# A change to a kernel

A Trainium2 kernel in Tile. Each change is traced through the code before it is run; then its result is given, and at the end why.

## The inputs

From the reference program:

~~~python
D_MODEL = 1024
BATCH = 1
SEQ = 256
DEPTH = 2
N_MIXERS = 2
N_POOL_LAYERS = (DEPTH + 1) // 2
N_MOBA_LAYERS = DEPTH // 2
POOL_WINDOWS = (2, 4, 8, 16)
N_POOL_GROUPS = len(POOL_WINDOWS)
POOL_GROUP = D_MODEL // N_POOL_GROUPS
HEAD_DIM = 64
N_HEADS = D_MODEL // HEAD_DIM
MOBA_BLOCK = 256
MOBA_TOPK = 3
Q_CHUNK = 128
NUM_BUCKETS = 32
MAX_DISTANCE = 1024
D_FF = 4 * D_MODEL
EPS = 1e-6
DEPTH_2 = 1
N_META = 16
GDN_HEADS = D_MODEL // 256
GDN_DK = 128
GDN_DV = 128
FOX_HEADS = D_MODEL // 128
FOX_DH = 64
D_MIX = GDN_HEADS * GDN_DV + FOX_HEADS * FOX_DH
CONV_K = 4
CHUNK = 64
BLOCK_Q = 128
D_FF_2 = -(-8 * D_MODEL // (3 * 256)) * 256
MASK_VALUE = -1e30
GDN_QKV = 2 * GDN_HEADS * GDN_DK + GDN_HEADS * GDN_DV
IN_SIZES = (GDN_HEADS * GDN_DK, GDN_HEADS * GDN_DK, GDN_HEADS * GDN_DV, GDN_HEADS * GDN_DV,
            GDN_HEADS, GDN_HEADS,
            FOX_HEADS * FOX_DH, FOX_HEADS * FOX_DH, FOX_HEADS * FOX_DH, FOX_HEADS)
D_IN = sum(IN_SIZES)
def setup_inputs(seed=0):
    out = dict(first_inputs(seed))
    for name, value in second_inputs(seed + 1).items():
        if name != "x":
            out[name + "_2"] = value
    return out
def setup_inputs(seed=0):
    import zlib
    import numpy as np
    out = dict(_drawn_inputs(seed))
    spreads = {}
    factors = {'norm_mix': 6.763,
     'norm_mlp': 3.533,
     'pool_scale': 3.283,
     'attn_norm_w_2': 3.532,
     'gdn_norm_w_2': 22.208,
     'ffn_norm_w_2': 12.621,
     'final_norm_w_2': 23.117,
     'fgate_b_2': 2.99}
    for name, (base, spread) in spreads.items():
        noise = np.random.default_rng([zlib.crc32(name.encode()), seed]).standard_normal(out[name].shape)
        drawn = base * np.exp(spread * noise) if base else spread * noise
        out[name] = __import__('jax').numpy.asarray(drawn.astype(out[name].dtype))
    for name, factor in factors.items():
        out[name] = (out[name] * factor).astype(out[name].dtype)
    return out
~~~

## The kernel

This version passes the check below. Parts that the changes do not touch are left out, as marked.

~~~python
import numpy as np
import concourse.bacc as bacc
import concourse.bass as bass
import concourse.tile as tile
from concourse import mybir
from concourse.bass_utils import run_bass_kernel_spmd
F32 = mybir.dt.float32
F32R = mybir.dt.float32r
I32 = mybir.dt.int32
AF = mybir.ActivationFunctionType
ALU = mybir.AluOpType
P = 128
D = 1024
KT = D // P
S = 256
NMETA = 16
# ... lines 17 to 21 left out
PADW = 16
NH = 16
GH = 4
FH = 8
PIECE = 1024
# ... lines 27 to 34 stand in the diff
H_P = 2.8
H_L = 2.0
H_T = 6.5
H_V = 2.0
H_TL = 5.0
DELAY = 3
C_FEAT = 0.6
# ... lines 42 to 45 left out
NUP = 2
# ... lines 47 to 63 left out
def shape_constants():
    bd = np.zeros((P, B_N), np.float32)
# ... lines 66 to 72 left out
        same = (i[:, None] // (2 * m)) == (i[None, :] // (2 * m))
# ... lines 74 to 76 left out
    mk[:, M_FMASK + T2 - P:M_FMASK + T2] = np.where(i[None, :] <= i[:, None], 0.0, NEG)
    own = (i[:, None] == i[None, :]).astype(np.float32)
    for g, w in enumerate(POOL_WINDOWS):
        back = i[None, :] - i[:, None]
        near = (back >= 0) & (back < w)
# ... lines 82 to 88 stand in the diff
        bd[:, B_PREV + g * PADW:B_PREV + (g + 1) * PADW] = ((back + P < w) * np.float32(1.0 / w))[:, :PADW]
    bucket = np.zeros(S, np.int64)
    for b, s in enumerate(T5_STARTS):
        bucket[s:] = b
    onehot = np.zeros((32, 384), np.float32)
    onehot[bucket[255 - np.arange(S)], np.arange(S)] = 1.0
    return np.eye(P, dtype=np.float32), bd, mk, onehot, pooled1
V_NMIX0, V_NMLP0, V_NMIX1, V_NMLP1, V_ATT, V_FFN, V_C = 0, 1, 2, 3, 4, 5, 6
V_B = 7
V_BG, V_POOL = 15, 16
def interleave(main, filler, ratio=None):
    owed = 0.0
    for r in main:
        owed += r if ratio is None else ratio
# ... lines 103 to 105 left out
    for _ in filler:
        pass
def filled(main, filler):
# ... lines 109 to 111 left out
        while owed > 0:
            owed -= next(filler, owed)
    for _ in filler:
        pass
def costing(gen, cost):
# ... lines 117 to 127 stand in the diff
        after = {n: [] for n in ops}
        for n, o in ops.items():
            for k in o[2]:
                after[k].append(n)
        def to_end(n):
            if n not in way:
                way[n] = ops[n][1] + max([to_end(k) for k in after[n]], default=0.0)
            return way[n]
        loads = [n for n, o in ops.items() if o[0] == "dma"]
# ... lines 137 to 159 stand in the diff
    from contextlib import ExitStack
    ctx = ExitStack()
    with ctx:
        const = ctx.enter_context(tc.tile_pool(name="const", bufs=1))
        wraw = ctx.enter_context(tc.tile_pool(name="wraw", bufs=3))
        wsp = ctx.enter_context(tc.tile_pool(name="wsp", bufs=5))
        big = ctx.enter_context(tc.tile_pool(name="big", bufs=9))
        work = ctx.enter_context(tc.tile_pool(name="work", bufs=2))
        pacc = ctx.enter_context(tc.tile_pool(name="pacc", bufs=4, space=bass.MemoryType.PSUM))
        pmm = ctx.enter_context(tc.tile_pool(name="pmm", bufs=2, space=bass.MemoryType.PSUM))
        ptp = ctx.enter_context(tc.tile_pool(name="ptp", bufs=2, space=bass.MemoryType.PSUM))
        dram = ctx.enter_context(tc.tile_pool(name="dram", bufs=1, space=bass.MemoryType.DRAM))
        def acc_tile(name):
            return pacc.tile([P, 512], F32, tag="acc", name=name)
        def mm_tile(name):
            return pmm.tile([P, 512], F32, tag="mm", name=name)
        def tp_tile(name):
            return ptp.tile([P, 512], F32, tag="tp", name=name)
        def big_tile(name, dt=F32, cols=2176):
            return big.tile([P, cols], dt, tag="big", name=name)
        def raw_piece(src, name):
            cols = src.shape[1]
            r = wraw.tile([P, 2048], F32, tag="raw", name=name)
            sp.dma_start(r[:, :cols], src)
# ... lines 184 to 194 left out
        class Chunk:
            def __init__(self, src, name, raw=None, spare=0, inmraw=0):
                self.src, self.name, self.spare, self.inmraw = src, name, spare, inmraw
                self.pieces = {}
                self.raw = {}
                if raw is not None:
                    sp.dma_start(raw[2], src)
                    self.raw[0] = raw[2]
# ... lines 203 to 207 left out
            def load(self, c0):
                if c0 not in self.raw:
                    n = min(2048, self.src.shape[1] - c0)
                    self.raw[c0] = raw_piece(self.src[:, c0:c0 + n], f"{self.name}_r{c0}")
            def piece_hi(self, i):
                c0 = i // 2 * 2048
                self.load(c0)
                r = self.raw[c0][:, i % 2 * PIECE:(i % 2 + 1) * PIECE]
                if i < self.spare or i < self.inmraw:
                    if i < self.inmraw:
                        both = p1.tile([P, 2048], F32R, tag="mraw", name=f"{self.name}_m{i}", bufs=2)
# ... lines 219 to 225 left out
                with later():
                    act.activation(hi, r, AF.Copy)
            def piece_lo(self, i):
                hi, lo = self.pieces[i]
                r = self.raw[i // 2 * 2048][:, i % 2 * PIECE:(i % 2 + 1) * PIECE]
# ... lines 231 to 236 left out
        def split_chunk(src, name, spare=0):
            return Chunk(src, name, spare=spare)
        def mm3(ps, l, r, first, last):
            pe.matmul(ps, l[0], r[0], start=first, stop=False)
            pe.matmul(ps, l[0], r[1], start=False, stop=False)
# ... lines 242 to 253 stand in the diff
            return vecs[:, v * KT:(v + 1) * KT]
        class InOrder:
            def __init__(self, pe):
                self.pe, self.last = pe, None
            def go(self, f, a, k):
                with ExitStack() as st:
                    if self.last is not None:
# ... lines 261 to 263 left out
            def matmul(self, *a, **k):
                self.go(self.pe.matmul, a, k)
            def transpose(self, *a, **k):
                self.go(self.pe.transpose, a, k)
        def rsqrt_col(v, n, name, rows=P):
# ... lines 269 to 271 left out
            y, h, t = y[:rows], h[:rows], t[:rows]
            vec.tensor_scalar(y.bitcast(I32), v.bitcast(I32), -0.5, RSQRT_MAGIC, ALU.mult, ALU.add)
            vec.tensor_scalar(h, v, -0.5, None, ALU.mult)
            for _ in range(3):
# ... lines 276 to 282 left out
        def square_sum(src, ss, n, name, rows=P):
            sq = work.tile([P, 512], F32, tag="sq", name=f"{name}_sq{n}", bufs=1)
            act.activation(sq[:rows], src, AF.Square, accum_out=ss[:rows, n:n + 1])
        def ss_tile(name):
            return work.tile([P, 2], F32, tag="ss", name=f"{name}_ss", bufs=4)
        def row_rstd(ss, name, rows=P):
# ... lines 289 to 291 left out
        def normed(xs, ss, name, rows=P):
            y = row_rstd(ss, name, rows)
            xn = big_tile(f"{name}_xn")[:rows, :D]
# ... lines 295 to 298 left out
        def sums_of(xs, name, rows=P):
            ss = ss_tile(name)
# ... lines 301 to 303 left out
        def transposed_h(xn, scale, shift, hi, lo, c0, name, rows=P):
            for g in range(2):
                tp = tp_tile(f"{name}_tp{g}")
# ... lines 307 to 310 left out
        def pair_scaled(tp, scale, shift, kt, name, rows=P, eng=act):
            hf = work.tile([P, T2 + 4], F32, tag="prob", name=f"{name}_hf{kt}", bufs=4)[:, :T2]
            hf = hf[:, :2 * P].rearrange("p (k n) -> p k n", k=2)[:, :, :rows]
            for k in range(2):
                o, src = hf[:, k], tp[:, (kt + k) % 4 * P:(kt + k) % 4 * P + rows]
                col = slice(kt + k, kt + k + 1)
# ... lines 317 to 323 left out
        def pair_split(hf, hi, lo, c0, kt, rows=P):
# ... lines 325 to 328 left out
        def modulated_group(tp, scale, shift, hi, lo, c0, g, name, rows=P):
# ... lines 330 to 337 left out
        p1 = p1ctx.enter_context(tc.tile_pool(name="p1", bufs=1))
        def t2k(name, bufs=T2K):
            return p1.tile([P, 512], F32, tag="t2k", name=name, bufs=bufs)
        crow = p1.tile([P, D], F32, name="crow")
        cact = const.tile([P, KT], F32, name="cact")
        c32 = t2k("c32")[:, :KT * 32].rearrange("p (k n) -> p k n", k=KT)
# ... lines 344 to 346 left out
        modcol = [const.tile([P, 4 * KT], F32, name=f"modcol{i}") for i in range(2)]
        gates = {}
        COL_OF = {0: 0, 1: 1, 3: 2, 4: 3}
        def gate_tile(i, j):
            if (i, j) not in gates:
                gates[i, j] = p1.tile([P, D], F32, tag="gate", name=f"gate{i}{j}", bufs=2)
# ... lines 353 to 356 left out
        def bias_of(i, s, kt):
            b0 = (V_B + i * 4 + COL_OF[s]) * KT + kt
            return vecs[:, b0:b0 + 1]
        def column(i, s, kt, w):
            dst = column_of(i, s, kt)
            vec.tensor_tensor_reduce(out=w, in0=w, in1=crow, scale=1.0, scalar=bias_of(i, s, kt), op0=ALU.mult,
                                     op1=ALU.add, accum_out=dst)
            if s in (1, 4):
                nv = (V_NMIX0, V_NMLP0, V_NMIX1, V_NMLP1)[2 * i + (s == 4)] * KT + kt
                vec.scalar_tensor_tensor(dst, dst, 1.0, vecs[:, nv:nv + 1], ALU.add, ALU.mult)
# ... lines 367 to 369 left out
                r = p1.tile([P, 2048], F32, tag="mraw", name=f"wmc{i}{pair}{kt}", bufs=2)
# ... lines 371 to 380 left out
                    r = p1.tile([P, 2048], F32, tag="mraw", name=f"wmg{i}{j}{hf}{q}", bufs=2)
# ... lines 382 to 422 left out
        def boundary(ac, gate, scale, shift, h, c0, name, final=None, ahead=None):
            with tc.manual_schedule(engines=VA | {mybir.EngineType.PE} if ahead else VA):
                ss = [ss_tile(f"{name}{t}") for t in range(2)]
                sq = [ss_tile(f"{name}q{t}") for t in range(2)] if final is not None else ss
                src = [x[:, t] for t in range(2)]
                if final is not None:
                    src = [big_tile(f"{name}_q{t}")[:, :D] for t in range(2)]
                xn = [big_tile(f"{name}_xn{t}")[:, :D] for t in range(2)]
# ... lines 431 to 442 left out
                def normalize(t):
# ... lines 444 to 464 left out
                def split(hf, t, kt):
# ... lines 466 to 483 left out
                if ahead:
# ... lines 485 to 513 left out
                    w.piece_lo(3)
                    normalize(1)
                    for kt in range(0, KT, 2):
                        split(scaled(1, kt), 1, kt)
                    set_fences()
                    return h
                normalize(0)
                add(1, 0)
                split(scaled(0, 0), 0, 0)
# ... lines 523 to 526 left out
                split(hf1, 0, 2)
                hf = scaled(0, 4)
                hf2 = scaled(0, 6)
                split(hf, 0, 4)
                normalize(1)
                split(hf2, 0, 6)
                for kt in range(0, KT, 2):
                    split(scaled(1, kt), 1, kt)
            set_fences()
            return h
        inorder = tc.manual_schedule(engines={mybir.EngineType.SP, mybir.EngineType.DVE, mybir.EngineType.Activation,
# ... lines 538 to 544 stand in the diff
                return [wsp.tile([P, PIECE], F32, tag=f"w{g}", name=f"{name}{g}") for g in ("hi", "lo")]
            pl, n = {"raw": (wraw, 3), "mraw": (p1, 2)}[where]
            r = pl.tile([P, 2048], F32, tag=where, name=name, bufs=n)
            return [r[:, :PIECE], r[:, PIECE:]]
        def first_load(where, srcs, name):
            rr = first_tile(where, name)
            for r, src in zip(rr, srcs):
                sp.dma_start(r, src)
            return rr
        def pair_rstd(ss, name):
            v = work.tile([P, 2], F32, tag="ssv2", name=f"{name}_v", bufs=2)
            for t in range(2):
                vec.tensor_scalar(v[:, t:t + 1], ss[t][:, 0:1], ss[t][:, 1:2], D * EPS, ALU.add, ALU.add)
# ... lines 558 to 612 stand in the diff
        y = pair_rstd(ss, "n0")
        xn0 = [big_tile(f"n0{t}")[:, :D] for t in range(2)]
        for t in range(2):
            vec.tensor_scalar(xn0[t], x[:, t], y[:, t:t + 1], None, ALU.mult)
        pks = [(mm_tile, tp_tile)[g % 2](f"pk{g}").rearrange("p (k n) -> p k n", k=2) for g in range(4)]
        def windows(g):
# ... lines 619 to 621 left out
        phl = phi, plo = hl_tiles("pool", S)
        hfs = {}
        def pool_scaled(kt):
            hf = hfs[kt] = work.tile([P, T2 + 4], F32, tag="prob", name=f"pool_hf{kt}", bufs=4)[:, :S]
            act.activation(hf, pks[kt // 2][:, kt % 2], AF.Copy, scale=modcol[0][:, KT + kt:KT + kt + 1])
        def pool_shifted(kt):
            g = kt // 2
            vec.scalar_tensor_tensor(hfs[kt], ones1[g // 2][:, g % 2 * S:(g % 2 + 1) * S], modcol[0][:, kt:kt + 1], hfs[kt],
                                     ALU.mult, ALU.add)
        def to_hi(hl, kt):
            act.activation(hl[0][:, kt], hfs[kt], AF.Copy)
# ... lines 633 to 640 stand in the diff
            ps = pouts[g] = acc_tile(f"pool{g}").rearrange("p (k n) -> p k n", k=2)
            for k2 in range(2):
                for k in range(2):
                    kt = 2 * g + k
                    mm3(ps[:, k2], wp(kt * 256 + k2 * P, P), (phi[:, kt], plo[:, kt]), k == 0, k == 1)
        gate = const.tile([P, KT], F32, name="gate0")
# ... lines 647 to 656 stand in the diff
        def by_token(kt):
            if kt % 4 == 0:
                for t in range(2):
                    xadd[t, kt // 4] = (mm_tile, tp_tile)[t](f"xadd{t}{kt // 4}")
            for t in range(2):
# ... lines 662 to 669 stand in the diff
        def norm_factors():
            ys.append(pair_rstd(ss, "mlp0n"))
        def normalize(t, eng):
            if t not in xn:
                xn[t] = big_tile(f"mlp0_xn{t}")[:, :D]
            if eng is vec:
                vec.tensor_scalar(xn[t][:, :512], x[:, t, :512], ys[0][:, t:t + 1], None, ALU.mult)
            else:
                act.activation(xn[t][:, 512:], x[:, t, 512:], AF.Copy, scale=ys[0][:, t:t + 1])
        def by_feature(kt):
            if kt % 2 == 0:
                pl = (mm_tile, tp_tile)[kt // 2 % 2]
                xnT[kt // 2] = pl(f"mlp0_tp{kt // 2}").rearrange("p (k n) -> p k n", k=2)
            for t in range(2):
                pe.transpose(xnT[kt // 2][:, kt % 2, t * P:(t + 1) * P], xn[t][:, kt * P:(kt + 1) * P], ident)
        mlp0_h = hl_tiles("mlp0", S)
        wus = [Chunk(a["w_up00"][c], f"wu0{c}", spare=(0, 4)[c]) for c in range(NUP)]
        ups = {}
        def mlp_scaled(kt):
            hfs[kt] = work.tile([P, T2 + 4], F32, tag="prob", name=f"mlp0_hf{kt}", bufs=4)[:, :S]
            act.activation(hfs[kt], xnT[kt // 2][:, kt % 2], AF.Identity,
                           bias=modcol[0][:, 2 * KT + kt:2 * KT + kt + 1], scale=modcol[0][:, 3 * KT + kt:3 * KT + kt + 1])
        def up_first_chunk(c, kt):
            for t in range(2):
                if kt == 0:
# ... lines 695 to 790 stand in the diff
        set_fences()
        pending = gate_units(0, 1) + pair_units(1, 0) + gate_units(1, 0) + pair_units(1, 1) + gate_units(1, 1)
        ride_after = []
        def ride(left):
            if len(pending) > left:
                with later(), tc.issue_after(ride_after[0]) if ride_after else ExitStack():
                    pending.pop(0)()
        def hl(pair, kt, cols):
            return pair[0][:, kt, cols], pair[1][:, kt, cols]
        def ws_steps(w, h, ft, ps, c0=0, n=S, grain=4):
            for kt in range(KT):
                mm3(ps, w(ft * PIECE + kt * P, P), hl(h, kt, slice(c0, c0 + n)), kt == 0, kt == KT - 1)
                if (kt + 1) % grain == 0:
                    yield
        def weights_stationary(w, h, ft, ps, c0=0, n=S):
            for _ in ws_steps(w, h, ft, ps, c0, n):
                pass
        def tm_steps(w, h, tok0, m, ps):
            for kt in range(KT):
                mm3(ps, hl(h, kt, slice(tok0, tok0 + m)), w(kt * 512, 512), kt == 0, kt == KT - 1)
                if kt % 2:
                    yield
        def token_major(w, h, tok0, m, ps):
            for _ in tm_steps(w, h, tok0, m, ps):
                pass
        def split_to(dst_hi, dst_lo, src):
            act.activation(dst_hi, src, AF.Copy)
            vec.tensor_tensor(dst_lo, src, dst_hi.bitcast(F32), ALU.subtract)
        def rows_steps(nchunk, chunk, aT, name, before_last, tiles=None, hold=False):
# ... lines 820 to 859 left out
        def mlp(i, h, w0, wn, at, ahead=None):
            def act2(src, name):
# ... lines 862 to 864 left out
                sq = t2k(f"{name}q")[:, :n]
# ... lines 866 to 869 left out
            def token_acts(ab, t, ps, name):
                sq = act2(ps, f"up{name}{t}")
                tp = tp_tile(f"upt{name}{t}")
# ... lines 873 to 889 left out
            def up(j):
# ... lines 891 to 918 left out
        def softmax_rows(ps, bias, n, name, p=None):
            if p is None:
                p = work.tile([P, T2 + 4], F32, tag="prob", name=f"{name}_p", bufs=4)[:, :n]
            m = work.tile([P, 1], F32, tag="pmax", name=f"{name}_m", bufs=4)
            nm = work.tile([P, 1], F32, tag="pnmax", name=f"{name}_nm", bufs=4)
            sm = work.tile([P, 1], F32, tag="psum", name=f"{name}_s", bufs=4)
# ... lines 925 to 1011 left out
                    st["po"] = acc_tile(f"pv{kt}")
# ... lines 1013 to 1132 left out
        def t4(tag, name, bufs=1):
            return p2.tile([P, GH, P], F32, tag=tag, name=name, bufs=bufs)
        def row272(name, n=T2):
            return work.tile([P, T2 + 4], F32, tag="prob", name=name, bufs=4)[:, :n]
# ... lines 1137 to 1158 left out
        ps = acc_tile("small")
        for kt in range(KT):
# ... lines 1161 to 1226 left out
        hold = [big_tile(f"hold{i}")[:, :2048].rearrange("p (s h n) -> p s h n", s=4, h=GH) for i in range(2)]
# ... lines 1228 to 1238 left out
        done = set()
# ... lines 1240 to 1278 left out
                sq = work.tile([P, 512], F32, tag="sq", name=f"{nm}sq{h}", bufs=1)
# ... lines 1280 to 1441 left out
                sq = work.tile([P, 512], F32, tag="sq", name=f"{nm}so{h}", bufs=1)
# ... lines 1443 to 1492 left out
                    st["po"] = tp_tile(f"fpv{h}")
# ... lines 1494 to 1619 left out
        def until(what):
            while what not in done:
                yield 1.0
        def mixed(j, k, t):
            src = out_tile(("ofox", "ogdn")[j])
# ... lines 1625 to 1641 left out
        def gate_up_first():
            w = wg0
            ab = fa_tile(0)
            for t in range(2):
# ... lines 1646 to 1648 left out
                tp = tp_tile(f"gut{t}")
# ... lines 1650 to 1671 left out
        ss = [ss_tile(f"fd{t}") for t in range(2)]
# ... lines 1673 to 1682 left out
def layout(inp):
    f = np.ascontiguousarray
    g = lambda n: np.asarray(inp[n])
    def col(v):
        return v.reshape(KT, P).T
    def kmajor(w, cols):
        k, n = w.shape
        return f(w.reshape(k // P, P, n // cols, cols).transpose(2, 1, 0, 3).reshape(n // cols, P, (k // P) * cols))
    def ftmajor(w, cols=512):
        k, n = w.shape
        v = w.reshape(k // P, P, n // cols, cols // P, P).transpose(2, 1, 3, 0, 4)
        return f(v.reshape(n // cols, P, (cols // P) * k))
    def rowchunk(w, rows):
        k, n = w.shape
        return f(w.reshape(k // rows, rows // P, P, n).transpose(0, 2, 1, 3).reshape(k // rows, P, (rows // P) * n))
    d = {}
    d["x"] = f(g("x").reshape(2, P, D))
    ident, bands, masks, onehot, pooled1 = shape_constants()
    d["ident"] = ident
    d["bands"] = bands
    d["masks"] = masks
    d["onehot"] = onehot
    bm = g("b_mod").reshape(2, 6, D)
    vs = [g("norm_mix")[0], g("norm_mlp")[0], g("norm_mix")[1], g("norm_mlp")[1],
          g("attn_norm_w_2")[0], g("ffn_norm_w_2")[0], g("c")[0]]
    for i in range(2):
        vs += [bm[i, s] for s in (0, 1, 3, 4)]
    vs += [bm[0, 2], g("pool_scale")[0]]
# ... lines 1711 to 1721 stand in the diff
    d["rel_bias"] = f(g("rel_bias"))
    wq = g("w_qkv")[0]
    quarters = kmajor(wq[:, 2 * D:], 256)
    d["w_v"] = np.stack([kmajor(wq[:, 2 * D:], 512)[0], np.concatenate(quarters[2:], axis=1)])
    d["w_qk"] = ftmajor(wq[:, :2 * D])
# ... lines 1727 to 1734 left out
    d["conv_w"] = f(g("conv_w_2")[0].reshape(4, 12, P).transpose(2, 1, 0))
    d["gdn_norm_w"] = f(g("gdn_norm_w_2")[0])
    d["w_out"] = rowchunk(g("w_out_2")[0], 512)
    wg, wu = g("w_gate_2")[0], g("w_up_2")[0]
    d["w_gu0"] = kmajor(f(np.concatenate([wg[:, :256], wu[:, :256]], axis=1)), 512)[0]
    gu = np.stack([wg[:, 256:], wu[:, 256:]]).reshape(2, D, DFF2 // 256 - 1, 2, P)
    d["w_gu"] = ftmajor(f(gu.transpose(1, 2, 3, 0, 4).reshape(D, -1)))
# ... lines 1742 to 1744 left out
    d["w_up00"] = kmajor(g("w_up")[0][:, :NUP * 512], 512)
    d["w_up_0"] = ftmajor(g("w_up")[0][:, NUP * 512:])
# ... lines 1747 to 1749 left out
def program(arrays):
# ... lines 1751 to 1753 left out
    for name, arr in arrays.items():
        feeds[f"in_{name}_dram"] = arr
        aps[name] = nc.dram_tensor(f"in_{name}_dram", arr.shape, mybir.dt.from_np(arr.dtype),
                                   kind="ExternalInput").ap()
# ... lines 1758 to 1766 left out
~~~

## The check

Each version is built for the chip and then run in the instruction-level simulator with its race detector on. The run must end, and the outputs must be finite and agree with the reference within bounds. A version can fail by a data race, a semaphore race, a deadlock, NaN or inf, wrong values, a read of memory that it has not written, or a refusal by the build. The simulator fills memory that was never written with NaN and refuses most reads of bytes that still belong to an earlier tile. Tile gives a tile its slot at its first write; tiles of one tag take their slots in the order in which the code first writes them, while other ready work may be reordered; a deadlock over slots is found when the kernel is built.

## Change 1, to the kernel above

~~~diff
--- before.py
+++ after.py
@@ -27,8 +27,8 @@
 RSQRT_MAGIC = 1597463007.0
 T5_STARTS = [0, 1, 2, 3, 4, 5, 6, 7, 8, 9, 10, 11, 12, 13, 14, 15, 16, 21, 27, 35, 46, 59, 77, 99, 128, 166, 216]
 B_BAND = 0
-B_FIRST = 4 * 128
-B_PREV = 2 * B_FIRST
+B_EDGE = 4 * 128
+B_PREV = B_EDGE + 4 * PADW
 B_N = B_PREV + 4 * PADW
 R_GATE = 2.0
 H_S = 1.0
@@ -82,7 +82,7 @@
         bd[:, B_BAND + g * P:B_BAND + (g + 1) * P] = near * np.float32(1.0 / w) - own
         cnt = np.minimum(i + 1, w).astype(np.float32)
         first = near / cnt[None, :] - own
-        bd[:, B_FIRST + g * P:B_FIRST + (g + 1) * P] = first
+        bd[:, B_EDGE + g * PADW:B_EDGE + (g + 1) * PADW] = first[:, :PADW]
         pooled1[0, g * S:g * S + P] = first.sum(0)
         pooled1[0, g * S + P:(g + 1) * S] = (near * np.float32(1.0 / w) - own).sum(0)
         pooled1[0, g * S + P:g * S + P + PADW] += ((back + P < w) * np.float32(1.0 / w)).sum(0)[:PADW]
@@ -117,11 +117,25 @@
     for _ in gen:
         yield cost
 class Plan:
-    LAG = {"dma": 1.1}
-    def __init__(self, free):
-        self.free, self.ops = dict(free), {}
-    def op(self, name, eng, cost, needs, f, *args):
-        self.ops[name] = [eng, cost, list(needs), f, args]
+    LAG = {"dma": 0.4}
+    TO_START = 1.8
+    def __init__(self, free, places):
+        self.free, self.ops, self.places = dict(free), {}, dict(places)
+        self.held = {k: [] for k in places}
+    def op(self, name, eng, cost, needs, f, *args, hold=None, more=()):
+        self.ops[name] = [eng, cost, list(needs), f, args, ([hold] if hold else []) + list(more)]
+    def hold(self, kind, until):
+        self.held[kind].append(list(until))
+    def place(self, kind, done, got):
+        held = self.held[kind] + [["?"] for k, _ in got if k == kind]
+        ends = [max([done[k] for k in until], default=0.0) for until in held if all(k in done for k in until)]
+        n = len(held)
+        if n < self.places[kind]:
+            return 0.0
+        taken = n - len(ends)
+        if taken >= self.places[kind]:
+            return None
+        return sorted(ends)[n - self.places[kind]]
     def run(self):
         ops = self.ops
         way = {}
@@ -137,23 +151,40 @@
         done, order, left = {}, [], dict(ops)
         while left:
             ready = []
-            for n, (eng, cost, needs, _, _) in left.items():
+            for n, (eng, cost, needs, _, _, hold) in left.items():
                 if eng == "dma" and n != loads[0] or any(k not in done for k in needs):
                     continue
-                t = max([self.free[eng]] + [done[k] for k in needs])
-                ready.append((t, -to_end(n), n))
-            first = min(ready)
-            eng, cost = ops[first[2]][:2]
-            t, _, n = min((r for r in ready if ops[r[2]][0] == eng and r[0] <= first[0] + 0.02), key=lambda r: r[1])
+                at, got = max([done[k] for k in needs], default=0.0), []
+                for kinds, until in hold:
+                    free = [(t, k) for k in kinds if (t := self.place(k, done, got)) is not None]
+                    if not free:
+                        break
+                    t, kind = min(free, key=lambda f: f[0])
+                    at = max(at, t)
+                    got.append((kind, until))
+                if len(got) < len(hold):
+                    continue
+                if eng == "dma" and at:
+                    at += self.TO_START
+                ready.append((max(self.free[eng], at), -to_end(n), n, got))
+            if not ready:
+                raise ValueError(f"no step is ready of {list(left)[:20]}")
+            first = min(ready, key=lambda r: r[:3])
+            eng = ops[first[2]][0]
+            t, _, n, got = min((r for r in ready if ops[r[2]][0] == eng and r[0] <= first[0] + 0.02), key=lambda r: r[1])
             if eng == "dma":
                 loads.pop(0)
+            for kind, until in got:
+                self.hold(kind, until)
+            cost = ops[n][1]
             self.free[eng] = t + cost
-            done[n] = t + cost + self.LAG.get(eng, 0.1)
-            order.append((t, n))
+            done[n] = t + cost + self.LAG.get(eng, 0.15)
+            order.append((t, n, got))
             del left[n]
         self.done = done
-        for t, n in order:
-            ops[n][3](*ops[n][4])
+        for t, n, got in order:
+            f, args, hold = ops[n][3:]
+            f(*args, *([got[0][0]] if got and len(hold[0][0]) > 1 else []))
 def build(tc, a, out):
     nc = tc.nc
     vec, act, pe, pool, sp = nc.vector, nc.scalar, nc.tensor, nc.gpsimd, nc.sync
@@ -242,12 +273,12 @@
             pe.matmul(ps, l[1], r[0], start=False, stop=last)
         x = const.tile([P, 2, D], F32, name="x")
         rows0 = big_tile("rows0")
-        sp.dma_start(rows0[:1, :2 * D], a["c"])
         vecs = const.tile([P, 17 * KT], F32, name="vecs")
         ident = const.tile([P, P], F32, name="ident")
-        sp.dma_start(vecs, a["vecs"])
         for t in range(2):
             sp.dma_start(x[:, t], a["x"][t])
+        act.dma_start(vecs, a["vecs"])
+        act.dma_start(rows0[:1, :2 * D], a["c"])
         ones = const.tile([P, P], F32, name="ones")
         pool.memset(ones, 1.0)
         def vcol(v):
@@ -538,7 +569,7 @@
                                               mybir.EngineType.Pool, mybir.EngineType.PE})
         inorder.__enter__()
         bands = big_tile("bands")[:, :B_N]
-        sp.dma_start(bands, a["bands"])
+        act.dma_start(bands, a["bands"])
         halves = [slice(hf * 512, (hf + 1) * 512) for hf in range(2)]
         def first_tile(where, name):
             if where == "split":
@@ -558,55 +589,62 @@
             y = rsqrt_col(v, 2, name)
             vec.tensor_scalar(y, y, 32.0, None, ALU.mult)
             return y
-        def shift_columns(kt, where):
-            return first_load(where, (a["w_modp"][1, kt], a["w_modp"][1, kt + 1]), f"wms{kt}")
-        def first_gate(j, where):
-            return first_load(where, (a["w_modp"][0, 2 * j], a["w_modp"][0, 2 * j + 1]), f"wmp{j}")
-        crp = [acc_tile(f"crow{hf}") for hf in range(2)]
-        for hf, c in enumerate(halves):
-            pe.matmul(crp[hf], ones[:1], rows0[:1, c], start=True, stop=True)
-        for hf, c in enumerate(halves):
-            act.activation(crow[:, c], crp[hf], AF.Silu)
+        def c_rows(hf):
+            ps = acc_tile(f"crow{hf}")
+            pe.matmul(ps, ones[:1], rows0[:1, halves[hf]], start=True, stop=True)
+            act.activation(crow[:, halves[hf]], ps, AF.Silu)
+        for hf in range(2):
+            c_rows(hf)
         ones1 = [t2k(f"ones1{hf}") for hf in range(2)]
         for hf in range(2):
             ps = acc_tile(f"ones1p{hf}")
             pe.matmul(ps, ones[:1], rows0[:1, D + hf * 512:D + (hf + 1) * 512], start=True, stop=True)
             act.activation(ones1[hf], ps, AF.Copy)
-        def section_load(sec, hf, q, where):
-            src = a["w_mods"][sec, hf, q]
-            return first_load(where, (src[:, :1024], src[:, 1024:]), f"wms{sec}{hf}{q}")
+        SECTIONS = (1, 0, 2, 4, 3)
+        def section_load(sec, q, where):
+            src = a["w_mods"][sec, q]
+            return first_load(where, (src[:, :1024], src[:, 1024:]), f"wms{sec}{q}")
         sums32 = {}
-        def section_product(sec, hf, q, rr):
-            if q == 0:
-                sums32[sec, hf] = acc_tile(f"sec{sec}{hf}")
-            ps = sums32[sec, hf]
-            for k in range(4):
-                rows = slice(32 * k, 32 * k + 32)
-                pe.matmul(ps[rows], c32[:, 4 * q + k], rr[k // 2][:, k % 2 * 512:(k % 2 + 1) * 512], start=q == 0,
-                          stop=q == 1)
-        def section_rows(sec, hf):
-            t = t2k(f"secr{sec}{hf}")
-            act.activation(t, sums32[sec, hf], AF.Copy)
-            sums32[sec, hf] = t
-        def section_turn(sec, hf):
-            t = sums32[sec, hf]
-            ps = sums32[sec, hf] = acc_tile(f"secc{sec}{hf}")
-            for k in range(4):
-                pe.matmul(ps[:, k:k + 1], t[:, k * P:(k + 1) * P], ones[:, 0:1], start=True, stop=True)
-        def section_columns(sec, hf):
-            s = (1, 0, 4)[sec]
-            j = COL_OF[s] * KT + 4 * hf
-            dst = modcol[0][:, j:j + 4]
-            b0 = (V_B + COL_OF[s]) * KT + 4 * hf
-            vec.tensor_tensor(dst, sums32[sec, hf][:, 0:4], vecs[:, b0:b0 + 4], ALU.add)
-            if s:
-                nv = (V_NMLP0 if s == 4 else V_NMIX0) * KT + 4 * hf
-                vec.scalar_tensor_tensor(dst, dst, 1.0, vecs[:, nv:nv + 4], ALU.add, ALU.mult)
+        def section_product(sec, q, rr, where):
+            ps = sums32[sec, q] = {"acc": acc_tile, "mm": mm_tile, "tp": tp_tile}[where](f"sec{sec}{q}")
+            for kt in range(KT):
+                rows = slice(32 * (kt % 4), 32 * (kt % 4) + 32)
+                pe.matmul(ps[rows, :256], c32[:, kt], rr[kt // 4][:, kt % 4 * 256:(kt % 4 + 1) * 256], start=kt < 4,
+                          stop=kt >= 4)
+        secr = {}
+        def section_rows(sec, q, eng):
+            t = secr[sec, q] = t2k(f"secr{sec}{q}")[:, :256]
+            if eng is vec:
+                vec.tensor_copy(t, sums32[sec, q][:, :256])
+            else:
+                act.activation(t, sums32[sec, q][:, :256], AF.Copy)
+        def section_turn(sec, q):
+            for k in range(2):
+                pe.matmul(sums32[sec, q][:, 256 + k:257 + k], secr[sec, q][:, k * P:(k + 1) * P], ones[:, 0:1],
+                          start=True, stop=True)
+        def section_columns(sec, q):
+            s = SECTIONS[sec]
+            col = sums32[sec, q][:, 256:258]
+            if s == 2:
+                dst = gate[:, 2 * q:2 * q + 2]
+                b = vcol(V_BG)[:, 2 * q:2 * q + 2]
+            else:
+                j = COL_OF[s] * KT + 2 * q
+                dst = modcol[0][:, j:j + 2]
+                b0 = (V_B + COL_OF[s]) * KT + 2 * q
+                b = vecs[:, b0:b0 + 2]
+            vec.tensor_tensor(dst, col, b, ALU.add)
+            if s == 2:
+                vec.tensor_tensor(dst, dst, vcol(V_POOL)[:, 2 * q:2 * q + 2], ALU.mult)
+            elif s in (1, 4):
+                nv = (V_NMLP0 if s == 4 else V_NMIX0) * KT + 2 * q
+                vec.scalar_tensor_tensor(dst, dst, 1.0, vecs[:, nv:nv + 2], ALU.add, ALU.mult)
         def pooling(o, l, g):
             band = bands[:, B_BAND + g * P:B_BAND + (g + 1) * P]
-            first = bands[:, B_FIRST + g * P:B_FIRST + (g + 1) * P]
+            edge = bands[:, B_EDGE + g * PADW:B_EDGE + (g + 1) * PADW]
             prev = bands[:, B_PREV + g * PADW:B_PREV + (g + 1) * PADW]
-            pe.matmul(o[:, :P], l[0], first, start=True, stop=True)
+            pe.matmul(o[:, :PADW], l[0], edge, start=True, stop=True)
+            pe.matmul(o[:, PADW:P], l[0], band[:, PADW:], start=True, stop=True)
             pe.matmul(o[:, P:], l[1], band, start=True, stop=False)
             pe.matmul(o[:, P:P + PADW], l[0], prev, start=False, stop=True)
         ss = [sums_of(x[:, t], f"n0{t}") for t in range(2)]
@@ -633,8 +671,9 @@
         def to_lo(hl, kt):
             vec.tensor_tensor(hl[1][:, kt], hfs[kt], hl[0][:, kt].bitcast(F32), ALU.subtract)
         wp = Chunk(a["w_pool"], "wpool")
-        def load_pool():
-            wp.raw[0] = p1.tile([P, 2048], F32, tag="mraw", name="wpool", bufs=2)
+        def load_pool(where):
+            wp.raw[0] = {"raw": wraw, "mraw": p1}[where].tile([P, 2048], F32, tag=where, name="wpool",
+                                                               bufs={"raw": 3, "mraw": 2}[where])
             sp.dma_start(wp.raw[0], a["w_pool"])
         pouts = {}
         def pool_product(g):
@@ -647,10 +686,6 @@
         g1 = {}
         xadd = {}
         ss = [ss_tile(f"pool{t}") for t in range(2)]
-        def gate_sum(kt, w):
-            vec.tensor_tensor_reduce(out=w, in0=w, in1=crow, scale=1.0, scalar=vcol(V_BG)[:, kt:kt + 1],
-                                     op0=ALU.mult, op1=ALU.add, accum_out=gate[:, kt:kt + 1])
-            vec.tensor_scalar(gate[:, kt:kt + 1], gate[:, kt:kt + 1], vcol(V_POOL)[:, kt:kt + 1], None, ALU.mult)
         def pool_gated(kt):
             hfs[kt] = work.tile([P, T2 + 4], F32, tag="prob", name=f"pool_o{kt}", bufs=4)[:, :S]
             act.activation(hfs[kt], pouts[kt // 2][:, kt % 2], AF.Copy, scale=gate[:, kt:kt + 1])
@@ -662,8 +697,14 @@
                 pe.transpose(xadd[t, kt // 4][:, kt % 4 * P:(kt % 4 + 1) * P], hfs[kt][:, t * P:(t + 1) * P], ident)
         def x_add(t, hf):
             add_to_x(xadd[t, hf], t, hf, None, None, f"pool{t}{hf}")
-        def x_square(t, hf):
-            square_sum(x[:, t, hf * 512:(hf + 1) * 512], ss[t], hf, f"pool{t}")
+        def x_square(t, hf, eng):
+            xs = x[:, t, hf * 512:(hf + 1) * 512]
+            if eng is act:
+                square_sum(xs, ss[t], hf, f"pool{t}")
+                return
+            sq = t2k(f"poolsq{t}")
+            vec.tensor_tensor_reduce(out=sq, in0=xs, in1=xs, scale=1.0, scalar=0.0, op0=ALU.mult, op1=ALU.add,
+                                     accum_out=ss[t][:, hf:hf + 1])
         ys = []
         xn = {}
         xnT = {}
@@ -695,96 +736,101 @@
                     ups[c, t] = acc_tile(f"up0{c}{t}")
                 hl = [p[:, kt, t * P:(t + 1) * P] for p in mlp0_h]
                 mm3(ups[c, t], hl, wus[c](kt * 512, 512), kt == 0, kt == KT - 1)
-        plan = Plan({"dma": 3.0, "vec": 11.0, "act": 9.5, "pe": 6.0})
+        plan = Plan({"dma": 6.2, "vec": 11.0, "act": 10.0, "pe": 9.0},
+                    {"mraw": 2, "raw": 3, "split": 5, "acc": 4, "mm": 2, "tp": 2, "prob": 4, "t2k": 5, "big": 9})
         op = plan.op
         loaded = {}
-        places = {"mraw": [], "raw": [], "split": []}
-        def take(where, readers):
-            n = {"mraw": 2, "raw": 3, "split": 5}[where]
-            places[where].append(readers)
-            return places[where][-1 - n] if len(places[where]) > n else []
+        every = lambda n: [n + str(k) for k in range(KT)]
+        plan.hold("big", [])
+        for n in range(3):
+            plan.hold("big", [f"win{g}" for g in range(4)])
+        for n in range(2):
+            plan.hold("big", [f"prod{g}" for g in range(4)])
+            plan.hold("big", ["end"])
+        for n in range(4):
+            plan.hold(("mm", "tp")[n % 2], [f"phf{k}" for k in (2 * n, 2 * n + 1)])
+        op("end", "pe", 0.0, every("up0") + every("up1"), lambda: None)
         def load(name, where, cost, f, *args, readers):
-            op(name, "dma", cost, take(where, readers), keep, name, f, args)
-        def keep(name, f, args):
-            loaded[name] = f(*args)
-        def section(sec, places):
-            for hf in range(2):
-                n = f"sec{sec}{hf}"
-                for q in range(2):
-                    where = places[2 * hf + q]
-                    load(f"{n}{q}", where, 2.6, section_load, sec, hf, q, where, readers=[f"{n}m{q}"])
-                    op(f"{n}m{q}", "pe", 2.0, [f"{n}{q}"] + [f"{n}m0"] * q,
-                       lambda hf=hf, q=q, n=n: section_product(sec, hf, q, loaded[f"{n}{q}"]))
-                op(f"{n}r", "act", 0.65, [f"{n}m1"], section_rows, sec, hf)
-                op(f"{n}t", "pe", 1.0, [f"{n}r"], section_turn, sec, hf)
-                op(f"{n}c", "vec", 0.4, [f"{n}t"], section_columns, sec, hf)
-        section(0, ("mraw", "mraw", "raw", "raw"))
-        section(1, ("raw", "split", "split", "split"))
-        op("ident", "dma", 0.2, [], sp.dma_start, ident, a["ident"])
-        load("wp", "mraw", 2.6, load_pool, readers=["wph0", "wpl0", "wph1", "wpl1"])
+            op(name, "dma", cost, [], lambda *w: loaded.update({name: f(*args, *w)}), hold=(where, readers))
+        def section(sec, q, psum, eng):
+            n = f"s{sec}{q}"
+            load(n, ("mraw", "raw", "split"), 2.56, section_load, sec, q, readers=[n + "m"])
+            op(n + "m", "pe", 1.1, [n] + ["tok7"] * (sec > 2), lambda *w: section_product(sec, q, loaded[n], w[0] if w else psum[0]),
+               hold=(psum, [n + "c"]))
+            op(n + "r", ("act", "vec")[eng is vec], 0.4, [n + "m"], section_rows, sec, q, eng, hold=(("t2k",), [n + "t"]))
+            op(n + "t", "pe", 0.5, [n + "r"], section_turn, sec, q)
+            op(n + "c", "vec", 0.35, [n + "t"], section_columns, sec, q)
         for g in range(4):
-            op(f"win{g}", "pe", 2.6, [], windows, g)
+            op(f"win{g}", "pe", 2.6, ["xn"], windows, g)
+        op("xn", "vec", 1.0, [], lambda: None)
+        for sec in range(2):
+            for q in range(4):
+                section(sec, q, ("acc",), act)
         for kt in range(KT):
-            op(f"phf{kt}", "act", 0.4, [f"sec0{kt // 4}c", f"win{kt // 2}"] + [f"plo{kt - 4}"] * (kt > 3), pool_scaled, kt)
-            op(f"pst{kt}", "vec", 0.42, [f"phf{kt}", f"sec1{kt // 4}c"], pool_shifted, kt)
-            op(f"phi{kt}", "act", 0.35, [f"pst{kt}"], to_hi, phl, kt)
-            op(f"plo{kt}", "vec", 0.35, [f"phi{kt}"], to_lo, phl, kt)
+            op(f"phf{kt}", "act", 0.42, [f"s0{kt // 2}c", f"win{kt // 2}"], pool_scaled, kt, hold=(("prob",), [f"plo{kt}"]))
+            op(f"pst{kt}", "vec", 0.36, [f"phf{kt}", f"s1{kt // 2}c"], pool_shifted, kt)
+            op(f"phi{kt}", "act", 0.4, [f"pst{kt}"], to_hi, phl, kt)
+            op(f"plo{kt}", "vec", 0.36, [f"phi{kt}"], to_lo, phl, kt)
+        op("ident", "dma", 0.2, [], lambda: sp.dma_start(ident, a["ident"]))
+        load("wp", ("mraw", "raw"), 2.56, load_pool, readers=["wph0", "wpl0", "wph1", "wpl1"])
         for i in range(2):
-            op(f"wph{i}", "act", 0.95, ["wp"] + take("split", [f"prod{2 * i}", f"prod{2 * i + 1}"]), wp.piece_hi, i)
+            op(f"wph{i}", "act", 1.0, ["wp"], wp.piece_hi, i, hold=(("split",), [f"prod{2 * i}", f"prod{2 * i + 1}"]))
             op(f"wpl{i}", "vec", 1.15, [f"wph{i}"], wp.piece_lo, i)
         for g in range(4):
-            op(f"prod{g}", "pe", 1.6, [f"wpl{g // 2}", f"plo{2 * g}", f"plo{2 * g + 1}"], pool_product, g)
+            op(f"prod{g}", "pe", 1.6, [f"wpl{g // 2}", f"plo{2 * g}", f"plo{2 * g + 1}"], pool_product, g,
+               hold=(("acc",), [f"po{2 * g}", f"po{2 * g + 1}"]))
+        for q in range(4):
+            section(2, q, ("mm", "tp"), act)
         for kt in range(KT):
-            if kt % 2 == 0:
-                where = ("mraw", "raw", "raw", "raw")[kt // 2]
-                load(f"g1{kt // 2}", where, 2.6, first_gate, kt // 2, where, readers=[f"gate{kt}", f"gate{kt + 1}"])
-            n = f"gate{kt}"
-            op(n, "vec", 1.4, [f"g1{kt // 2}"], lambda kt=kt: gate_sum(kt, loaded[f"g1{kt // 2}"][kt % 2]))
-            op(f"po{kt}", "act", 0.4, [n, f"prod{kt // 2}", f"plo{kt + 4}" if kt < 4 else f"tok{kt - 4}"], pool_gated, kt)
-            op(f"tok{kt}", "pe", 0.25, [f"po{kt}", "ident"] + [f"tok{kt - 1}"] * (kt > 0), by_token, kt)
+            op(f"po{kt}", "act", 0.42, [f"s2{kt // 2}c", f"prod{kt // 2}"], pool_gated, kt, hold=(("prob",), [f"tok{kt}"]))
+            needs = [f"po{kt}", "ident"] + [f"tok{kt - 1}"] * (kt > 0)
+            op(f"tok{kt}", "pe", 0.3, needs, by_token, kt,
+               more=[((("mm", "tp")[t],), [f"add{t}{kt // 4}"]) for t in range(2)] if kt % 4 == 0 else ())
             if kt % 4 == 3:
                 for t in range(2):
-                    op(f"add{t}{kt // 4}", "vec", 0.65, [f"tok{kt}"], x_add, t, kt // 4)
-                    op(f"sq{t}{kt // 4}", "act", 0.63, [f"add{t}{kt // 4}"], x_square, t, kt // 4)
-        section(2, ("split", "split", "mraw", "mraw"))
-        op("y", "vec", 2.6, [f"sq{t}{hf}" for t in range(2) for hf in range(2)], norm_factors)
+                    op(f"add{t}{kt // 4}", "vec", 0.66, [f"tok{kt}"], x_add, t, kt // 4)
+                    eng = vec if kt == 7 and t else act
+                    op(f"sq{t}{kt // 4}", ("act", "vec")[eng is vec], 0.75, [f"add{t}{kt // 4}"], x_square, t, kt // 4, eng)
+        op("y", "vec", 2.9, [f"sq{t}{hf}" for t in range(2) for hf in range(2)], norm_factors)
         for t in range(2):
-            op(f"xn{t}v", "vec", 0.4, ["y"], normalize, t, vec)
-            op(f"xn{t}a", "act", 0.6, ["y"], normalize, t, act)
+            hold = (("big",), ["feat7"])
+            op(f"xn{t}v", "vec", 0.45, ["y"], normalize, t, vec, hold=hold)
+            op(f"xn{t}a", "act", 0.65, ["y", f"xn{t}v"], normalize, t, act)
+        def load_chunk(w, name, h):
+            load(f"{name}{h}", ("raw",), 2.56, w.load, 2048 * h,
+                 readers=[f"{name}{e}{i}" for i in (2 * h, 2 * h + 1) for e in "hl"])
+            c = int(name[2:])
+            for i in (2 * h, 2 * h + 1):
+                op(f"{name}h{i}", "act", 1.0, [f"{name}{h}", "po7"] + [f"{name}h{i - 1}"] * (i > 0), w.piece_hi, i,
+                   hold=(("big",) if i < w.spare else ("split",), [f"up{c}{2 * i}", f"up{c}{2 * i + 1}"]))
+                op(f"{name}l{i}", "vec", 1.15, [f"{name}h{i}"], w.piece_lo, i)
+        for p in range(4):
+            for sec in (3, 4):
+                section(sec, p, ("mm", "tp"), (act, act, vec, vec)[p])
+            if p % 2 == 0:
+                for c in range(NUP):
+                    load_chunk(wus[c], f"wu{c}", p // 2)
         for kt in range(KT):
-            op(f"feat{kt}", "pe", C_FEAT, [f"xn{t}{'va'[kt > 3]}" for t in range(2)] + [f"feat{kt - 1}"] * (kt > 0),
-               by_feature, kt)
-        def load_chunk(w, name, h):
-            load(f"{name}{h}", "raw", 2.6, w.load, 2048 * h,
-                 readers=[f"{name}{e}{i}" for i in (2 * h, 2 * h + 1) for e in "hl"])
-            for i in (2 * h, 2 * h + 1):
-                mine = take("split", [f"up0{k}" for k in (2 * i, 2 * i + 1)]) if i >= w.spare else []
-                op(f"{name}h{i}", "act", 0.95, [f"{name}{h}"] + [f"{name}h{i - 1}"] * (i > 0) + mine, w.piece_hi, i)
-                op(f"{name}l{i}", "vec", 1.15, [f"{name}h{i}"], w.piece_lo, i)
-        for c in range(NUP):
-            load_chunk(wus[c], f"wu{c}", 0)
-        for kt in range(KT):
+            f = f"feat{kt}"
+            needs = [f"xn{t}{'va'[kt > 3]}" for t in range(2)] + [f"feat{kt - 1}"] * (kt > 0)
             if kt % 2 == 0:
-                load(f"sh{kt}", "mraw", 2.6, shift_columns, kt, "mraw", readers=[f"col3{kt}", f"col3{kt + 1}"])
-            op(f"col3{kt}", "vec", 1.2, [f"sh{kt // 2 * 2}"],
-               lambda kt=kt: column(0, 3, kt, loaded[f"sh{kt // 2 * 2}"][kt % 2]))
-            op(f"mhf{kt}", "act", 0.45, [f"sec2{kt // 4}c", f"col3{kt}", f"feat{kt // 2 * 2 + 1}",
-                                         f"tok{kt + 4}" if kt < 4 else f"mlo{kt - 4}"], mlp_scaled, kt)
-            op(f"mhi{kt}", "act", 0.35, [f"mhf{kt}"], to_hi, mlp0_h, kt)
-            op(f"mlo{kt}", "vec", 0.35, [f"mhi{kt}"], to_lo, mlp0_h, kt)
+                needs += [f"s4{kt // 2}r", f"s3{kt // 2}r"]
+            op(f, "pe", 0.3, needs, by_feature, kt,
+               hold=(("mm", "tp")[kt // 2 % 2:][:1], [f"mhf{kt}", f"mhf{kt + 1}"]) if kt % 2 == 0 else None)
+            op(f"mhf{kt}", "act", 0.45, [f"s3{kt // 2}c", f"s4{kt // 2}c", f"feat{kt // 2 * 2 + 1}"], mlp_scaled, kt,
+               hold=(("prob",), [f"mlo{kt}"]))
+            op(f"mhi{kt}", "act", 0.4, [f"mhf{kt}"], to_hi, mlp0_h, kt)
+            op(f"mlo{kt}", "vec", 0.36, [f"mhi{kt}"], to_lo, mlp0_h, kt)
             for c in range(NUP):
-                op(f"up{c}{kt}", "pe", 1.3, [f"mlo{kt}", f"wu{c}l{kt // 2}", "sec21t"] + [f"up{c}{kt - 1}"] * (kt > 0),
-                   up_first_chunk, c, kt)
-            if kt == 3:
-                for c in range(NUP):
-                    load_chunk(wus[c], f"wu{c}", 1)
+                op(f"up{c}{kt}", "pe", 1.4, [f"mlo{kt}", f"wu{c}l{kt // 2}"]  + [f"up{c}{kt - 1}"] * (kt > 0),
+                   up_first_chunk, c, kt, more=[(("acc",), ["end"])] * 2 if kt == 0 else ())
         wu02 = split_chunk(a["w_up_0"][0], "wu02")
         last_load = [None]
         def last_chunk(c0):
             wu02.load(c0)
             last_load[0] = nc.cur_bb.bb.instructions[-1]
         for h in range(2):
-            load(f"wu02{h}", "raw", 2.6, last_chunk, 2048 * h, readers=[])
+            load(f"wu02{h}", ("raw",), 2.56, last_chunk, 2048 * h, readers=[])
         plan.run()
         first_loads = last_load[0]
         inorder.__exit__(None, None, None)
@@ -1711,11 +1757,10 @@
     d["c"] = f(np.concatenate([g("c"), pooled1], axis=1))
     d["vecs"] = f(np.concatenate([col(v) for v in vs], axis=1))
     wm = g("w_mod").reshape(2, 2, 4, P, 6, 2, 512)
-    wm = wm.transpose(0, 4, 5, 1, 3, 2, 6).reshape(2, 6, 2, 2, P, 2048)
-    d["w_modg"] = f(wm[:, [2, 5]])
-    d["w_mods"] = f(wm[0, [1, 0, 4]])
+    d["w_modg"] = f(wm.transpose(0, 4, 5, 1, 3, 2, 6)[:, [2, 5]].reshape(2, 2, 2, 2, P, 2048))
+    ws = g("w_mod")[0].reshape(KT, P, 6, 4, 256).transpose(2, 3, 1, 0, 4).reshape(6, 4, P, 2048)
+    d["w_mods"] = f(ws[[1, 0, 2, 4, 3]])
     wc = g("w_mod").reshape(2, D, 6, KT, P).transpose(0, 2, 3, 4, 1)
-    d["w_modp"] = f(wc[0, [2, 3]])
     d["w_modc"] = f(np.concatenate([wc[1, [1, 4]], wc[1, [0, 3]]], axis=-1))
     d["b_gate"] = f(bm[:, [2, 5]])
     d["w_pool"] = f(g("w_pool")[0].reshape(4, 2, P, 256).transpose(2, 0, 1, 3).reshape(P, 2048))
~~~

### Trace

1. The hunks, in order.
   - Constants: `B_EDGE` = 512, `B_PREV` = 576, `B_N` = 640; `bd` keeps only 16 edge columns per group.
   - `Plan`: slot accounting through `place`, `hold` and `more`, with the chosen pool passed to the step.
   - `vecs`, `c` and `bands` are loaded from the ACT queue.
   - Sections: five sections of four quarters, in `acc`, `mm` or `tp` banks, with t2k copies; the DVE column sums for the gate and shift are removed.
   - `pooling`: four matmuls in place of three.
   - `load_pool` takes a pool; `x_square` may run on DVE.
   - The whole step list is rewritten. `layout`: `w_mods` reordered, `w_modp` dropped.

2. Do the edge columns stand for the old `first` block? For column j >= 15, `cnt` = min(j+1, w) = w, as w <= 16. So columns 16..127 of `first` are near/w - own. The band has near * (1/w) - own, and w is a power of two, so the values are equal. Group 3 occupies edge columns 560..575, then prev 576..639: 640 in all. Closed.

3. Written-bits in `pooling`. `o[:, :16]` and `o[:, 16:128]` start and stop at once. `o[:, 128:]` then starts, clearing the bank's bits but no data, and sets bits for 128..255. `o[:, 128:144]` accumulates with start=False right after it. The PSUM page of the Trainium skill says a start clears bits only, so the earlier columns stay. Correct.

4. Does `w_mods` match the product? (KT, P, 6, 4, 256) transposed by (2,3,1,0,4) gives [section, quarter, P, kt, 256], so row offset kt*256. The product reads `rr[kt // 4][:, kt % 4 * 256:...]`: kt=0 at 0, kt=5 at 1024+256, kt=7 at 1792. The section order `[1, 0, 2, 4, 3]` equals `SECTIONS`. `w_modg` picks [2,5] on axis 1 before the reshape, where it formerly picked after; the array is the same.

5. Accumulation by quadrant. kt=0..3 start on rows 0, 32, 64, 96; kt=4..7 add on the same rows. Each start clears only its own 32-partition quadrant, as the PSUM page states. `section_rows` copies columns 0..255 out. `section_turn` then writes columns 256 and 257 of the bank, each with start=True; the second start clears bits, not the first column's data. Tile orders the copy before these writes, since they touch the same bank. The sum over 128 partitions joins all eight kt, as the old q/k form did. The preparation of `c32` is not printed, and its use per kt is unchanged.

6. Columns and biases. Quarter q covers features 256q..256q+255, so columns 2q, 2q+1. For s=3, j = 16+2q, without a norm factor, as `column` did. For s=4, j = 24+2q with V_NMLP0. For s=2, `gate` = (sum + V_BG) * V_POOL, as in the removed `gate_sum`. `gate` is a closure name, bound before `plan.run()`. All eight columns of each row are written before `phf`, `pst`, `po` and `mhf`, through the `s..c` needs.

7. Arguments from the planner. `len(hold[0][0]) > 1` adds the pool name. Section loads have three kinds, so `section_load(sec, q, where)` is complete. Products with ("acc",) get none and use `psum[0]`; those with ("mm","tp") get one. `tok0` has hold=None and a first `more` kind of one name: no extra argument. `feat` slices to ("mm",) or ("tp",): none. `load_pool` gets its pool. `wus[c].load` and `last_chunk` have ("raw",): none.

8. Is `place` sound? With n held and m finished, a slot exists only if n - m < places, and then the (n-places)-th earliest end is used. An end counts only when every step of `until` is in `done`, which means already emitted. Hence each recorded allocation follows its recorded releasers in the emitted order. `["?"]` never ends, so `up00` counts two separate acc tiles. The slots come from a free pool, so the matching need not rotate.

9. Slot counts by pool.
   - acc: s0 and s1, then prod, then four `ups`; `up00` and `up10` take 2+2 of 4, when prod tiles are freed by `po`.
   - mm/tp: `pks` take 2+2 until `phf`; `xadd` takes one each at tok0 and tok4; section 2 fits between, and sections 3 and 4 wait for tok7. A feat pair holds a bank until mhf, but needs `s3r` and `s4r` first, so the columns it waits for need no new slot.
   - split: four wu0 pieces held until up0, one left, and loads may use mraw.
   - big: at the end mlp0_h 2, wu1 4, xn 2 = 8 of 9; wu1 pieces wait for po7, after every prod.

10. Could the planner find no ready step? Loads go in the order s00..s13, ident, wp, s20..s23, s30, s40, wu00, wu10, and so on. Raw places of wu00 and wu10 are freed by `wu..l`, which need only big or split places, not up steps. Sections free themselves by m. No cycle results. wu020 has readers=[], so it counts as ended; it and wu021 are the last raw writes in the plan, and SP waiting there holds no ACT or DVE step that frees a raw slot.

11. t2k: is 5 right? `c32` and two `ones1` tiles are live and not held in the plan. `T2K` is on an unprinted line; 5 fits a total of 8, and the printed lines do not decide. `poolsq1` takes one slot uncounted, at sq11, after tok7 and so after every `pst`; both `ones1` slots are free by then, and the tile is released after its one instruction.

12. Reuse of `hfs[kt]`. `pool_gated` replaces the entry after `prod`, which needs both `plo`. `mlp_scaled` replaces it after feat, which needs y, which needs tok7. The prob tiles are held to plo, tok and mlo, the last readers. Closed.

13. Engines and operands. ACT DMA is HWDGE, a plain copy. `vec.tensor_copy` reads PSUM and writes SBUF. `tensor_tensor_reduce` reads two SBUF views with the same start partition, and scalar 0.0 seeds the sum. The rows of `x` reach this DVE square only through `add`, a listed need. `bands` on ACT waits only for a free big slot, and Tile carries the semaphore to `windows`.

14. Weighing. No fault follows from the printed lines. The riskiest new access is the turn's write into columns 256..257 of the product's own bank; it is closed by the copy to `secr` first and by the start clearing bits, not data. What stays open is the unprinted t2k count, a possible slot deadlock. The forecast is a pass.

Verdict before the run: it passes the check (chance of passing: 77 in 100).

### Result

The version passed the check. It also gave the right result on a Trainium2 chip.

## Why change 1 passed

A near version deadlocked:

~~~text
DeadlockException: Deadlock detected!
Tile wms33_720 (needed by I-721, InstDMACopy from kernel.py::579) is waiting for a slot of tag 'mraw' of pool 'p1' (bufs=2); all of that tag's slots are held by wms31_541, wms41_572.
Tile sec31_583 (needed by I-584, InstMatmult from kernel.py::606) is waiting for a slot of tag 'tp' of pool 'ptp' (bufs=2); all of that tag's slots are held by sec40_552, xadd10_547.
Tile pool_o7_601 (needed by I-602, InstActivation from kernel.py::685) is waiting for a slot of tag 'prob' of pool 'work' (bufs=4); all of that tag's slots are held by pool_o3_521, pool_o4_564, pool_o5_579, pool_o6_593.
[cut]
~~~

From that version to this one (the hunks that bear on the fault; 5 others are left out):

~~~diff
--- before.py
+++ after.py
@@ -123,11 +123,12 @@
         self.free, self.ops, self.places = dict(free), {}, dict(places)
         self.held = {k: [] for k in places}
-    def op(self, name, eng, cost, needs, f, *args, hold=None):
-        self.ops[name] = [eng, cost, list(needs), f, args, hold]
+    def op(self, name, eng, cost, needs, f, *args, hold=None, more=()):
+        self.ops[name] = [eng, cost, list(needs), f, args, ([hold] if hold else []) + list(more)]
     def hold(self, kind, until):
-        self.held[kind].append((list(until), 0.0))
-    def place(self, kind, done):
-        ends = [max([done[k] for k in until], default=0.0) for until, _ in self.held[kind] if all(k in done for k in until)]
-        n = len(self.held[kind])
+        self.held[kind].append(list(until))
+    def place(self, kind, done, got):
+        held = self.held[kind] + [["?"] for k, _ in got if k == kind]
+        ends = [max([done[k] for k in until], default=0.0) for until in held if all(k in done for k in until)]
+        n = len(held)
         if n < self.places[kind]:
             return 0.0
@@ -154,32 +155,35 @@
                 if eng == "dma" and n != loads[0] or any(k not in done for k in needs):
                     continue
-                at, kind = max([done[k] for k in needs], default=0.0), None
-                if hold:
-                    free = [(t, k) for k in hold[0] if (t := self.place(k, done)) is not None]
+                at, got = max([done[k] for k in needs], default=0.0), []
+                for kinds, until in hold:
+                    free = [(t, k) for k in kinds if (t := self.place(k, done, got)) is not None]
                     if not free:
-                        continue
+                        break
                     t, kind = min(free, key=lambda f: f[0])
                     at = max(at, t)
+                    got.append((kind, until))
+                if len(got) < len(hold):
+                    continue
                 if eng == "dma" and at:
                     at += self.TO_START
-                ready.append((max(self.free[eng], at), -to_end(n), n, kind))
+                ready.append((max(self.free[eng], at), -to_end(n), n, got))
             if not ready:
                 raise ValueError(f"no step is ready of {list(left)[:20]}")
             first = min(ready, key=lambda r: r[:3])
             eng = ops[first[2]][0]
-            t, _, n, kind = min((r for r in ready if ops[r[2]][0] == eng and r[0] <= first[0] + 0.02), key=lambda r: r[1])
+            t, _, n, got = min((r for r in ready if ops[r[2]][0] == eng and r[0] <= first[0] + 0.02), key=lambda r: r[1])
             if eng == "dma":
                 loads.pop(0)
-            if kind:
-                self.held[kind].append((list(ops[n][5][1]), t))
+            for kind, until in got:
+                self.hold(kind, until)
             cost = ops[n][1]
             self.free[eng] = t + cost
             done[n] = t + cost + self.LAG.get(eng, 0.15)
-            order.append((t, n, kind))
+            order.append((t, n, got))
             del left[n]
         self.done = done
-        for t, n, kind in order:
-            f, args = ops[n][3:5]
-            f(*args, *([kind] if kind and len(ops[n][5][0]) > 1 else []))
+        for t, n, got in order:
+            f, args, hold = ops[n][3:]
+            f(*args, *([got[0][0]] if got and len(hold[0][0]) > 1 else []))
 def build(tc, a, out):
     nc = tc.nc
@@ -744,12 +756,12 @@
             n = f"s{sec}{q}"
             load(n, ("mraw", "raw", "split"), 2.56, section_load, sec, q, readers=[n + "m"])
-            op(n + "m", "pe", 1.1, [n], lambda *w: section_product(sec, q, loaded[n], w[0] if w else psum[0]),
+            op(n + "m", "pe", 1.1, [n] + ["tok7"] * (sec > 2), lambda *w: section_product(sec, q, loaded[n], w[0] if w else psum[0]),
                hold=(psum, [n + "c"]))
             op(n + "r", ("act", "vec")[eng is vec], 0.4, [n + "m"], section_rows, sec, q, eng, hold=(("t2k",), [n + "t"]))
             op(n + "t", "pe", 0.5, [n + "r"], section_turn, sec, q)
             op(n + "c", "vec", 0.35, [n + "t"], section_columns, sec, q)
-        op("win0", "pe", 4.5, [], windows, 0)
-        for g in range(1, 4):
-            op(f"win{g}", "pe", 4.5, [], windows, g)
+        for g in range(4):
+            op(f"win{g}", "pe", 2.6, ["xn"], windows, g)
+        op("xn", "vec", 1.0, [], lambda: None)
         for sec in range(2):
             for q in range(4):
@@ -772,13 +784,12 @@
         for kt in range(KT):
             op(f"po{kt}", "act", 0.42, [f"s2{kt // 2}c", f"prod{kt // 2}"], pool_gated, kt, hold=(("prob",), [f"tok{kt}"]))
-            needs = [f"po{kt}", "ident"] + [f"tok{kt - 1}"] * (kt > 0) + ["turned"] * (kt % 4 == 0)
-            op(f"tok{kt}", "pe", 0.3, needs, by_token, kt, hold=(("mm",), [f"add0{kt // 4}"]) if kt % 4 == 0 else None)
-            if kt % 4 == 0:
-                op(f"tp{kt}", "pe", 0.0, [f"tok{kt}"], lambda: None, hold=(("tp",), [f"add1{kt // 4}"]))
+            needs = [f"po{kt}", "ident"] + [f"tok{kt - 1}"] * (kt > 0)
+            op(f"tok{kt}", "pe", 0.3, needs, by_token, kt,
+               more=[((("mm", "tp")[t],), [f"add{t}{kt // 4}"]) for t in range(2)] if kt % 4 == 0 else ())
             if kt % 4 == 3:
                 for t in range(2):
                     op(f"add{t}{kt // 4}", "vec", 0.66, [f"tok{kt}"], x_add, t, kt // 4)
-                    op(f"sq{t}{kt // 4}", "act", 0.75, [f"add{t}{kt // 4}"], x_square, t, kt // 4)
-        op("turned", "pe", 0.0, ["s23t"], lambda: None)
+                    eng = vec if kt == 7 and t else act
+                    op(f"sq{t}{kt // 4}", ("act", "vec")[eng is vec], 0.75, [f"add{t}{kt // 4}"], x_square, t, kt // 4, eng)
         op("y", "vec", 2.9, [f"sq{t}{hf}" for t in range(2) for hf in range(2)], norm_factors)
         for t in range(2):
~~~

The easiest place to break is the order in which the planner hands out the `mm` and `tp` banks. The first token step of each half writes two new tiles, `xadd[0, ·]` and `xadd[1, ·]`. This version records both at once through `more=[((("mm", "tp")[t],), [f"add{t}{kt // 4}"]) ...]`, and products of sections 3 and 4 carry `["tok7"] * (sec > 2)`, so none can be emitted between the token steps.

The near version's `tok{kt}` held only `mm`. The `tp` tile was recorded by a later zero-cost step, `hold=(("tp",), [f"add1{kt // 4}"])`, and the sections had no `tok7` need. The planner could count a `tp` place as free after the code had taken it.

The message fits: `sec31_583` waits for `tp`, held by `sec40_552` and `xadd10_547`. `xadd10` is freed by its add, which follows `tok3`. Tile `pool_o3_521`, read by `tok3`, is still held and blocks `pool_o7_601`. Likely `tok3` stood behind the `sec31` product on the in-order PE queue, which closes the cycle. `wms33_720` waiting for `wms31_541` and `wms41_572` is then a consequence: their products do not run.

The deciding rule comes from the code and the message: in a fixed order, if no other slot of the tag can come free, a slot's releasers must not stand behind its next taker in an engine's queue, nor wait for it or for work behind it.

The trace in hindsight. Steps 8 and 9 decided it: releasers emitted before the next taker, one `mm` and one `tp` for `xadd`, sections 3 and 4 after `tok7`. Step 14 ranked the column 256..257 write above this slot order.

Step 8, "the (n-places)-th earliest end": `sorted(ends)[n - self.places[kind]]` is zero-based, so it is the (n-places+1)-th; with n equal to places, the first. The `["?"]` entry that step 8 names matters for `up00`, not for `tok0`, whose two tiles are of different kinds.

Step 6, "All eight columns of each row are written before `phf`": each step needs only the `s..c` of its own quarter, `kt // 2`, so only the two columns of that quarter are sure to be written. Each step reads just one of these from each row that it uses, so the conclusion stands.

Step 10, "need only big or split places": each `wu..l` follows its `wu..h`, which also needs `"po7"`. No cycle arises, as `po7` depends only on loads earlier in the order.

Step 11's "total of 8" rested on the left-out `T2K`; step 5 left the preparation of `c32` open. The pass settles that slots suffice and the values agree; the chip run also gave the right result.

To carry over. When a planner fixes the order of steps that take slots of shared tags, check that each step records every tile it first writes at that step. Check too that, where no other slot of the tag can come free, no releaser of a reused slot stands behind its next taker in an engine's queue, or waits for it or for work behind it.
